# Two-layer mLSTM, convolution and gating mixer with attention and feed-forward blocks

A Trainium2 kernel in Tile, and a series of changes to it. Each change is traced through the code, then its result is given.

In each layer, `projections` multiplies the normalized activations by weight blocks on the TensorEngine, in split high and low parts, and the vector, scalar and GPSIMD engines finish the results. Work that can run beside the projections is written as generators in the lanes `convl`, `statel` and `modl`; `hook` emits a few steps of each lane between groups of matmuls, and a `drain` emits what is left. Each row of `yb` first holds the input of a `conv` generator, which sums 31 taps into `yc`, and is later overwritten in place by the `u` branch; `conv_post` normalizes and gates `yc` in place. Short-lived tiles share the five `t3` slots of the pool `PJ`. Data dependencies follow the order in which instructions are emitted, so the position of a pump or a drain decides which contents of a buffer a step reads.

## The inputs

The reference program's inputs, by name, type and shape:

~~~text
x: float32 [1, 512, 1024]
c: float32 [1, 1024]
ctx: float32 [1, 256, 1024]
c_ctx: float32 [1024]
w_mod: float32 [2, 1024, 6144]
b_mod: float32 [2, 6144]
norm1_g: float32 [2, 1024]
w_in: float32 [2, 1024, 3088]
b_in: float32 [2, 3088]
mlstm_g: float32 [2, 512]
sgu_ln_g: float32 [2, 256]
sgu_ln_b: float32 [2, 256]
sgu_w: float32 [2, 4, 128, 128]
sgu_b: float32 [2, 4, 128]
conv_w: float32 [2, 31, 256]
conv_b: float32 [2, 256]
conv_ln_g: float32 [2, 256]
conv_ln_b: float32 [2, 256]
w_out: float32 [2, 1024, 1024]
norm2_g: float32 [2, 1024]
w_gu: float32 [2, 1024, 5632]
w_down: float32 [2, 2816, 1024]
final_g: float32 [1024]
p_2: float32 [2, 1, 512, 256]
a_w_in_2: float32 [1, 1024, 10240]
a_w_out_2: float32 [1, 1024, 1024]
b_w_in_2: float32 [1, 1024, 2304]
b_sinks_2: float32 [1, 16]
b_w_out_2: float32 [1, 1024, 1024]
c_w_in_2: float32 [0, 1024, 3632]
c_w_ck_2: float32 [0, 32, 64, 64]
c_w_cv_2: float32 [0, 32, 64, 64]
c_pos_2: float32 [0, 32, 64]
c_w_out_2: float32 [0, 1024, 1024]
ln_g_2: float32 [2, 1024]
ln_b_2: float32 [2, 1024]
ple_w_proj_2: float32 [2, 256, 1024]
ple_w_gate_2: float32 [2, 1024, 1024]
~~~

## The kernel

This version passes the check below. Parts that the changes do not touch are left out, as marked.

~~~python
from contextlib import ExitStack
import numpy as np
import concourse.bass as bass
import concourse.tile as tile
from concourse import mybir
F32 = mybir.dt.float32
F32R = mybir.dt.float32r
AF = mybir.ActivationFunctionType
ALU = mybir.AluOpType
AX = mybir.AxisListType
D = 1024
EPS = 1e-6
LN_EPS = 1e-5
ALPHA = 4.0 ** 0.25
KSCALE = 128.0 ** -0.5
GELU_C = 1.5957691216057308
SEGS_XC = [(0, 512), (512, 256)]
SEGS_X = [(0, 512)]
HID = 22
GROUPS = [list(range(0, 8)), list(range(8, 16)), list(range(16, 22))]
FCH = [4, 5, 0, 1, 2, 3]
BCH = [5, 4, 3, 2, 1, 0]
C_K, C_Q, C_CG, C_CA, C_U, C_O, C_MG, C_CW, C_CB, C_LG, C_LB = 0, 4, 8, 10, 12, 14, 18, 22, 84, 86, 88
NPCOL = 90
R_V0, R_V1, R_SV, R_SG, R_SB, NPROW = 0, 264, 528, 784, 1040, 1296
class Lane:
    def __init__(self):
        self.q = []
    def add(self, g):
        self.q.append(g)
    def pump(self, n):
        while n > 0 and self.q:
            try:
                next(self.q[0])
                n -= 1
            except StopIteration:
                self.q.pop(0)
    def drain(self):
        self.pump(1 << 30)
class Pending:
    def __init__(self):
        self.q = []
    def add(self, key, f):
        self.q.append((key, f))
    def keep(self, n):
        while len(self.q) > n:
            self.q.pop(0)[1]()
    def upto(self, key):
        while self.q and self.q[0][0] <= key:
            self.q.pop(0)[1]()
def emit(ctx, tc, a, out, dump=None):
    nc = tc.nc
    cnt = [0]
    def nm(s):
        cnt[0] += 1
        return f"{s}_{cnt[0]}"
    def opened(name, side="left", **kw):
        cm = tc.tile_pool(name=nm(name), bufs=1, side=side, reuse_waits="tile", **kw)
        pool = cm.__enter__()
        return cm, pool
    def close(p):
        p[0].__exit__(None, None, None)
    def T(pool, shape, tag, dt=F32, bufs=None):
        p = pool[1] if isinstance(pool, tuple) else pool
        kw = {} if bufs is None else {"bufs": bufs}
        return p.tile(list(shape), dt, name=nm(tag), tag=tag, **kw)
    cpool = ctx.enter_context(tc.tile_pool(name="const", bufs=1))
    sm = ctx.enter_context(tc.tile_pool(name="sm", bufs=2))
    wp = ctx.enter_context(tc.tile_pool(name="wp", bufs=2))
    w6 = ctx.enter_context(tc.tile_pool(name="w6", bufs=6))
    dr = ctx.enter_context(tc.tile_pool(name="dr", bufs=1, space=bass.MemoryType.DRAM))
    PS = {}
    def psum(mm_bufs, tr_bufs):
        for k in ("md", "tr", "mm"):
            if k in PS:
                close(PS[k])
        for k, b in (("mm", mm_bufs), ("tr", tr_bufs), ("md", 8 - mm_bufs - tr_bufs)):
            cm = tc.tile_pool(name=nm("ps_" + k), bufs=b, space=bass.MemoryType.PSUM, reuse_waits="tile")
            PS[k] = (cm, cm.__enter__())
    V, S, G, PE = nc.vector, nc.scalar, nc.gpsimd, nc.tensor
    ld = nc.sync.dma_start
    def mmt():
        return T(PS["mm"], [128, 512], "mm")
    def trt():
        return T(PS["tr"], [128, 512], "tr")
    def mdt():
        return T(PS["md"], [128, 512], "md")
    def act(o, i, f, **kw):
        return S.activation(o, i, f, **kw)
    def tt(o, x, y, op, e=None):
        return (e or V).tensor_tensor(out=o, in0=x, in1=y, op=op)
    def stt(o, x, s, y, op0, op1):
        V.scalar_tensor_tensor(out=o, in0=x, scalar=s, in1=y, op0=op0, op1=op1)
    def ts(o, x, s1, op0, s2=None, op1=None, e=None):
        if op1 is None:
            (e or V).tensor_scalar(out=o, in0=x, scalar1=s1, scalar2=None, op0=op0)
        else:
            (e or V).tensor_scalar(out=o, in0=x, scalar1=s1, scalar2=s2, op0=op0, op1=op1)
    MUL, ADD, SUB, MAX, MIN, POW = ALU.mult, ALU.add, ALU.subtract, ALU.max, ALU.min, ALU.pow
    def mm(o, l, r, start, stop, **kw):
        PE.matmul(o, lhsT=l, rhs=r, start=start, stop=stop, **kw)
    def noop():
        pass
    psum(4, 3)
    cT = cpool.tile([128, 8, 2], F32, name="cT")
    ld(cT, a["cT"])
    ident = cpool.tile([128, 128], F32, name="ident")
    triu = cpool.tile([128, 128], F32, name="triu")
    tril = cpool.tile([128, 128], F32, name="tril")
    def load_consts():
        for i, t in enumerate((ident, triu, tril)):
            ld(t, a["cst"][:, 128 * i:128 * i + 128])
    nhalf = cpool.tile([128, 8], F32, name="nhalf")
    G.memset(nhalf, -0.5)
    lncol = cpool.tile([128, 5, 8], F32, name="lncol")
# ... lines 116 to 126 left out
    def split(hi, lo, src, e=None):
        i = act(hi, src, AF.Copy)
        return i.ins, tt(lo, src, hi.bitcast(F32), SUB, e).ins
    def rstd_of(o, ms, eps, e_scale=None):
        n = ms.shape[1]
        v = T(sm, [128, n], "rv")
        if e_scale is None:
            ts(v, ms, eps, ADD)
        else:
            ts(v, ms, e_scale, MUL, eps, ADD)
        tt(o, v, nhalf[:, 0:n], POW, e=G)
# ... lines 138 to 149 left out
    def fm(wb, m0, H, segs):
        pss = [mmt()[:, 0:n] for (_, n) in segs]
        fm_into(pss, wb, m0, H, segs)
        return pss
    def fm_pair(wb, H, segs):
        pss = [[mmt()[:, 0:n] for (_, n) in segs] for _ in range(2)]
        for i, (o, n) in enumerate(segs):
            for q in range(0, n, 256):
                pend.upto((o + q) // 128 + 3)
                for m in range(2):
                    fm_into([pss[m][i][:, q:q + 256]], wb, 128 * m, H, [(o + q, 256)])
        return pss
    def tmj(lhs, wb, n0, n, ps):
        hi, lo = wb
        nk = hi.shape[1]
        for kc in range(nk):
            lh, ll = lhs(kc)
            mm(ps, lh, hi[:, kc, n0:n0 + n], kc == 0, False)
            mm(ps, lh, lo[:, kc, n0:n0 + n], False, False)
            mm(ps, ll, hi[:, kc, n0:n0 + n], False, kc == nk - 1)
# ... lines 170 to 186 left out
    def tok_lhs(H, t0):
        Hh, Hl = H
        return lambda kc: (Hh[:, kc, t0:t0 + 128], Hl[:, kc, t0:t0 + 128])
    def bcast_row(t, src_row):
        ld(t, src_row.partition_broadcast(128))
    csg = cpool.tile([128, 8, 2], F32, name="csg")
    act(csg, cT, AF.Sigmoid)
    cact = cpool.tile([128, 8, 32], F32, name="cact")
# ... lines 195 to 225 left out
    def mod_start(pool, pool2, fill):
        pss = [mdt()[:, 0:256], mmt()[:, 0:256]]
        for kc in range(8):
            for w in range(2):
# ... lines 230 to 233 left out
                for j in range(4):
                    mm(pss[w][32 * j:32 * j + 32, :], cact[:, kc, :], wm[:, 256 * j:256 * j + 256], kc == 0, kc == 7,
                       tile_position=(0, 32 * j))
            fill.pump(1)
        rows = T(pool, [128, 2, 256], "mrow")
        bm = T(pool, [128, 3, 256], "mbs")
# ... lines 240 to 252 left out
    def mcol(l, what, r):
        t = modc[l][what]
        return lambda kc: t[:, kc % 2, kc // 2, r:r + 1]
    def lcol(i):
        return lambda kc: lncol[:, i, kc:kc + 1]
# ... lines 258 to 261 left out
    def behind(es="AV"):
        st = ExitStack()
        for e in es:
            st.enter_context(tc.issue_after(lasts[e]))
        return st
# ... lines 267 to 278 left out
                pm = pt[:, 128 * m:128 * m + 128]
                if i == 0:
                    act(t32[:, m, :], pm, AF.Identity, scale=A(kc), bias=B(kc) if B else 0.0)
                elif B:
                    ts(t32[:, m, :], pm, A(kc), MUL, B(kc), ADD)
                else:
                    ts(t32[:, m, :], pm, A(kc), MUL)
            lasts["A"], lasts["VG"[i]] = split(H[0][:, 4 * i:4 * i + 4, t0:t0 + 128],
                                               H[1][:, 4 * i:4 * i + 4, t0:t0 + 128], t32, e=(V, G)[i])
    def sq_part(pool, ss, xt, n):
        jk = T(pool, [128, 256], "jk", bufs=2)
        act(jk, xt[:, 256 * n:256 * n + 256], AF.Square, scale=1.0 / 32.0, accum_out=ss[:, n:n + 1])
    def rms(pool, ss, rs=None):
        ms = ss
        if ss.shape[1] > 1:
            ms = T(sm, [128, 1], "ms")
            V.tensor_reduce(out=ms, in_=ss, axis=AX.X, op=ADD)
        if rs is None:
            rs = T(sm, [128, 1], "rs")
        rstd_of(rs, ms, EPS)
        dg = T(pool, [128, 128], "dg", bufs=2)
        ts(dg, ident, rs, MUL)
        return rs, dg
    def blocks(xt):
        return lambda kc: xt[:, 128 * kc:128 * kc + 128]
    def sst():
        return T(sm, [128, 4], "ss", bufs=6)
    def to_T(src, H, t0):
        for i in range(2):
            pt = trt()
            for m in range(4):
                PE.transpose(pt[:, 128 * m:128 * m + 128], src(4 * i + m), ident)
            pv = pt.rearrange("p (m t) -> p m t", m=4)
            split(H[0][:, 4 * i:4 * i + 4, t0:t0 + 128], H[1][:, 4 * i:4 * i + 4, t0:t0 + 128], pv)
    def halloc(pool, n):
        return T(pool, [128, 8, n], "Hh", F32R), T(pool, [128, 8, n], "Hl", F32R)
    pp = T(dr, [2, 4, 128, D], "pp")
    def p_proj(l, pT, ph, pl, stage):
        ld(pT, a["pT"][l])
        split(ph, pl, pT)
        wb = wblock(a["ple_p"][l], 2, 1024)
        for t in range(4):
            for n in range(2):
                ps = mmt()
                tmj(tok_lhs((ph, pl), 128 * t), wb, 512 * n, 512, ps)
                st = stage()
                act(st, ps, AF.Copy)
                ld(pp[l, t, :, 512 * n:512 * n + 512], st)
                yield
    xs = {}
    def scratch(k, n):
        xs[k] = T(dr, [n, 128, D], k)
        return xs[k]
    convl = Lane()
    statel = Lane()
    def projections(l, MIX, H, hook):
        last = l == 1
        segs = SEGS_X if last else SEGS_XC
        TT_ = 512 if last else 768
        allch = [0, 1, 2, 3, 4, 5]
        r = {}
        v = [T(MIX, [128, 4, 129], "v", bufs=6) for _ in allch]
        yc = T(MIX, [128, 2, TT_], "yc")
        yb = T(MIX, [128, 2, TT_], "yb")
        og = T(MIX, [128, 4, TT_], "og")
        pcol = T(MIX, [128, NPCOL], "pcol")
        kb = T(MIX, [128, 4], "kb")
        PJ = opened("pj", MIX[2])
        prow = T(PJ, [128, R_SV], "prow", bufs=1)
        col = lambda i: pcol[:, i:i + 1]
        def t3(n=768, dt=F32):
            return T(PJ, [128, n], "t3", dt, bufs=5)
        def win(i):
            return wblock(a["w_in"][l, i], 8, 256)
        gt = T(sm, [128, 6, 16], "gt", bufs=1)
        wbs = [wblock(a["w_vg"][l, b], 8, 264) for b in range(2)]
        bcast_row(prow, a["prow"][l, 0:R_SV])
        ld(pcol, a["pcol"][l])
        for c in allch:
            pend.upto(c + 2)
            for b in range(2):
                ps = mmt()
                tmj(tok_lhs(H, 128 * c), wbs[b], 0, 264, ps[:, 0:264])
                ro = (R_V0, R_V1)[b]
                tt(v[c][:, 2 * b:2 * b + 2, 0:128], ps[:, 0:256].rearrange("p (h d) -> p h d", h=2),
                   prow[:, ro:ro + 256].rearrange("p (h d) -> p h d", h=2), ADD)
                tt(gt[:, c, 8 * b:8 * b + 8], ps[:, 256:264], prow[:, ro + 256:ro + 264], ADD)
            G.memset(v[c][:, :, 128:129], 1.0)
            hook(0)
        pend.upto(9)
        kT = T(MIX, [128, 4, 768], "kT")
        qT = T(MIX, [128, 4, TT_], "qT")
        gates(l, gt, r, t3)
        for m in range(2):
            wb = win(4 + m)
            sg = t3()
            for p, (o, n) in zip(fm(wb, 0, H, segs), segs):
                act(sg[:, o:o + n], p, AF.Sigmoid, bias=col(C_CG + m), scale=1.0)
            hook(1)
            y = yb[:, m, :]
            for p, (o, n) in zip(fm(wb, 128, H, segs), segs):
                stt(y[:, o:o + n], p, col(C_CA + m), sg[:, o:o + n], ADD, MUL)
            convl.add(conv(m, y, yc[:, m, :], col, last, PJ))
            hook(1)
        ts(kb, pcol[:, C_K:C_K + 4], KSCALE, MUL)
        for b in range(2):
            wb = win(b)
            for m in range(2):
                h = 2 * b + m
                for p, (o, n) in zip(fm(wb, 128 * m, H, SEGS_XC), SEGS_XC):
                    act(kT[:, h, o:o + n], p, AF.Identity, scale=KSCALE, bias=kb[:, h:h + 1])
                hook(1)
        statel.add(states(l, kT, v, t3, r))
        for b in range(2):
            wb = win(2 + b)
            for m in range(2):
                h = 2 * b + m
                for p, (o, n) in zip(fm(wb, 128 * m, H, segs), segs):
                    act(qT[:, h, o:o + n], p, AF.Identity, bias=col(C_Q + h), scale=1.0)
                hook(1)
        convl.drain()
        conv_post(yc, col, TT_, t3)
        wb = win(7)
        for m in range(2):
            u, t1 = yb[:, m, :], t3()
            for p, (o, n) in zip(fm(wb, 128 * m, H, segs), segs):
                act(u[:, o:o + n], p, AF.Identity, bias=col(C_U + m), scale=1.0)
            gelu(u, t1[:, 0:TT_])
            hook(1)
        wb = win(6)
        nch = TT_ // 128
        prow = T(PJ, [128, NPROW - R_SV], "prow", bufs=1)
        bcast_row(prow, a["prow"][l, R_SV:NPROW])
        sgu = t3()
        ld(sgu, a["sgu"][l])
        sguw = sgu[:, 0:512].rearrange("p (g q) -> p g q", g=4)
        sgub = sgu[:, 512:768].rearrange("p (m q) -> p m q", m=2)
        sv = {}
        for c in range(nch):
            ps = mmt()
            tmj(tok_lhs(H, 128 * c), wb, 0, 256, ps[:, 0:256])
            hook(2)
            xx = t3(512)
            tt(xx[:, 0:256], ps[:, 0:256], prow[:, 0:256], ADD)
            gelu(xx[:, 0:256], xx[:, 256:512])
            if c % 3 == 0:
                svt = t3()
            o = svt[:, 256 * (c % 3):256 * (c % 3) + 256]
            row_ln(o, xx[:, 0:256], 256, EPS, prow[:, 256:512], prow[:, 512:768])
            sv[c] = o
        ogw = {}
        def og_piece(h):
            if h % 2 == 0:
                ogw[0] = win(8 + h // 2)
            for p, (o, n) in zip(fm(ogw[0], 128 * (h % 2), H, segs), segs):
                act(og[:, h, o:o + n], p, AF.Identity, bias=col(C_O + h), scale=1.0)
            if h == 3:
                act(og, og, AF.Sigmoid)
        og_piece(0)
        og_piece(1)
        for m in range(2):
            pss = [mmt()[:, 0:n] for (_, n) in segs]
            for c in range(nch):
                p = pss[c // 4]
                o = 128 * (c % 4)
                for g in range(2):
                    mm(p[64 * g:64 * g + 64, o:o + 128], sv[c][:, 64 * (2 * m + g):64 * (2 * m + g) + 64],
                       sguw[:, 2 * m + g, :], True, True, tile_position=(0, 64 * g))
            for p, (o, n) in zip(pss, segs):
                ybv = yb[:, m, o:o + n]
                mixed = t3(n)
                tt(mixed.rearrange("p (c t) -> p c t", t=128), p.rearrange("p (c t) -> p c t", t=128),
                   sgub[:, m, None, :].to_broadcast([128, n // 128, 128]), ADD)
                tt(ybv, ybv, mixed, MUL, e=G)
        statel.drain()
        close(PJ)
        r["og_piece"] = og_piece
        r.update(pcol=pcol, v=v, kT=kT, qT=qT, yc=yc, yb=yb, og=og, T=TT_)
        return r
    def gelu(x, t):
        act(t, x, AF.Square)
        ts(t, t, 0.044715, MUL, 1.0, ADD)
        tt(t, t, x, MUL, e=G)
        act(t, t, AF.Sigmoid, scale=GELU_C)
        tt(x, x, t, MUL, e=G)
    def row_ln(o, x, n, eps, g, b):
        st = T(sm, [128, 6], "bst")
        V.bn_stats(out=st, in_=x)
        mv = T(sm, [128, 2], "mv")
        V.bn_aggr(out=mv, in_=st)
        rs = T(sm, [128, 1], "rs")
        rstd_of(rs, mv[:, 1:2], eps)
        if g is None:
            ts(o, x, mv[:, 0:1], SUB, rs, MUL)
        else:
            stt(o, x, mv[:, 0:1], g, SUB, MUL)
            stt(o, o, rs, b, MUL, ADD)
    def conv(m, y, o, col, last, PJ):
        w = lambda j: col(C_CW + 31 * m + j)
        ts(o, y[:, 0:o.shape[1]], w(15), MUL, col(C_CB + m), ADD)
        yield
        for j in range(31):
            d = j - 15
            if d == 0:
                continue
            lo_, hi_ = max(0, -d), max(0, d)
            if m == 0:
                ov = o[:, 0:512].rearrange("p (r c) -> p r c", c=64)
                yv = y[:, 0:512].rearrange("p (r c) -> p r c", c=64)
                ov = ov[:, :, lo_:64 - hi_]
                stt(ov, yv[:, :, hi_:64 - lo_], w(j), ov, MUL, ADD)
            elif abs(d) <= 7:
                ov = o[:, 64 * lo_:512 - 64 * hi_]
                stt(ov, y[:, 64 * hi_:512 - 64 * lo_], w(j), ov, MUL, ADD)
            if not last:
                n = 256 - abs(d)
                ov = o[:, 512 + lo_:768 - hi_]
                yv = y[:, 512 + hi_:768 - lo_]
                if m == 1:
                    ct = T(PJ, [128, 256], "ct", bufs=1)
                    tt(ct[:, 0:n], yv, w(j).to_broadcast([128, n]), MUL, e=G)
                    tt(ov, ov, ct[:, 0:n], ADD, e=G)
                else:
                    stt(ov, yv, w(j), ov, MUL, ADD)
            yield
    def conv_post(yc, col, TT_, t3):
        for c2 in range(TT_ // 256):
            nt = t3(512)
            for i in range(2):
                t0 = 256 * c2 + 128 * i
                pt = trt()
                for m in range(2):
                    PE.transpose(pt[:, 128 * m:128 * m + 128], yc[:, m, t0:t0 + 128], ident)
                row_ln(nt[:, 256 * i:256 * i + 256], pt[:, 0:256], 256, EPS, None, None)
            pb = trt()
            for i in range(2):
                for m in range(2):
                    PE.transpose(pb[:, 256 * m + 128 * i:256 * m + 128 * i + 128],
                                 nt[:, 256 * i + 128 * m:256 * i + 128 * m + 128], ident)
            sg = t3(512)
            for m in range(2):
                o = yc[:, m, 256 * c2:256 * c2 + 256]
                act(o, pb[:, 256 * m:256 * m + 256], AF.Identity, scale=col(C_LG + m), bias=col(C_LB + m))
                act(sg[:, 256 * m:256 * m + 256], o, AF.Sigmoid)
                tt(o, o, sg[:, 256 * m:256 * m + 256], MUL, e=G)
    def gates(l, gt, r, t3):
        gpl = t3(432).rearrange("p (j d e) -> p j d e", j=6, d=2)
        gpi = t3(432).rearrange("p (j d e) -> p j d e", j=6, d=2)
        G.memset(gpl, 0.0)
        G.memset(gpi, 0.0)
        gv = gt.rearrange("p c (d two h) -> p c d two h", d=2, two=2)
        f = gv[:, :, :, 1, :]
        sh = [128, 6, 2, 4]
        ax = T(sm, sh, "ga", bufs=1)
        act(ax, f, AF.Abs)
        u = T(sm, sh, "gu", bufs=1)
        act(u, ax, AF.Exp, scale=-1.0)
        w = T(sm, sh, "gw", bufs=1)
        ts(w, u, 1.0, ADD)
        lw = T(sm, sh, "glw", bufs=1)
        act(lw, w, AF.Ln)
        rw = T(sm, sh, "grw", bufs=1)
        V.reciprocal(out=rw, in_=w)
        wm = T(sm, sh, "gwm", bufs=1)
        ts(wm, w, -1.0, ADD)
        tt(wm, u, wm, SUB)
        tt(wm, wm, rw, MUL)
        tt(lw, lw, wm, ADD)
        lf = T(sm, sh, "glf", bufs=1)
        ts(lf, f, 0.0, MIN)
        tt(lf, lf, lw, SUB)
# ... lines 550 to 564 left out
        M = T(w6, [36, 6, 128], "w")
# ... lines 566 to 597 left out
        W = T(w6, [36, 6, 128], "w")
# ... lines 599 to 609 left out
        ld(edb.rearrange("p d h e j -> p (d h e j)"),
           bass.AP(tensor=edd.tensor, offset=edd.offset, ap=[[0, 128], [1, 96]]))
        for d in range(2):
            p = slice(32 * d, 32 * d + 4)
            ld(mwd[d, :, :, 0, :], M[p])
            ld(mwd[d, :, :, 1, :], W[p])
        E = T(w6, [36, 6, 128], "w")
        tt(E, br, M, ADD)
        act(E, E, AF.Exp, scale=-1.0)
        pe_ = trt()
        for j in range(6):
            PE.transpose(pe_[:, 36 * j:36 * j + 36], E[:, j, :], ident[0:36, 0:36])
        ecol = T(cpool, [128, 6, 36], "ecol")
        V.tensor_copy(ecol, pe_[:, 0:216].rearrange("p (j e) -> p j e", j=6))
        ksc = T(cpool, [128, 2, 5, 4], "ksc")
        ev = edb[:, :, :, 0, :].rearrange("p d h j -> p d j h")
        tt(ksc[:, 0, 0:2], gcol[:, 0, 4:6], ev[:, 0, 0:2], SUB)
        tt(ksc[:, 0, 2:5], gcol[:, 0, 0:3], ev[:, 0, 2:5], SUB)
        tt(ksc[:, 1], gcol[:, 1, 5:0:-1], ev[:, 1, 0:5], SUB)
        act(ksc, ksc, AF.Exp)
        r.update(gcol=gcol, ecol=ecol, mwd=mwd, edb=edb, ksc=ksc)
    def states(l, kT, v, t3, r):
        edb = r["edb"]
        C = {}
        r["C"] = C
        for j in range(5):
            ct = T(w6, [128, 2, 4, 129], "w")
            for d, c in enumerate((FCH[j], BCH[j])):
                pk = trt()
                for h in range(4):
                    PE.transpose(pk[:, 128 * h:128 * h + 128], kT[:, h, 128 * c:128 * c + 128], ident)
                kt = t3(512)
                act(kt, pk, AF.Copy)
                vs = t3(516)
                vv = vs.rearrange("p (h e) -> p h e", h=4)
                tt(vv, v[c], r["ksc"][:, d, j, :, None].to_broadcast([128, 4, 129]), MUL)
                yield
                pcs = [trt() for _ in range(2)]
                for h in range(4):
                    mm(pcs[h // 2][:, 129 * (h % 2):129 * (h % 2) + 129], kt[:, 128 * h:128 * h + 128], vv[:, h, :],
                       True, True)
                for h in range(4):
                    pc = pcs[h // 2][:, 129 * (h % 2):129 * (h % 2) + 129]
                    if j == 0:
                        act(ct[:, d, h, :], pc, AF.Copy)
                    else:
                        stt(ct[:, d, h, :], C[j - 1][:, d, h, :], edb[:, d, h, 1, j:j + 1], pc, MUL, ADD)
                yield
            C[j] = ct
    def mlstm_out(RT, c, r, ydone):
        gcol, ecol, mwd = r["gcol"], r["ecol"], r["mwd"]
        kT, qT, v, og = r["kT"], r["qT"], r["v"], r["og"]
        cs = slice(128 * c, 128 * c + 128)
        js = [FCH.index(c), BCH.index(c)]
        t2 = lambda: T(RT, [128, 4, 128], "t2", bufs=9)
        mb, wb = [None, None], [None, None]
        for d in range(2):
            base = mwd[d, :, js[d], 0, :]
            mb[d] = t2()
            ld(mb[d], bass.AP(tensor=mwd.tensor, offset=base.offset, ap=[[0, 128], [1536, 4], [1, 128]]))
            if js[d] > 0:
                wb[d] = t2()
                ld(wb[d], bass.AP(tensor=mwd.tensor, offset=base.offset + 128, ap=[[0, 128], [1536, 4], [1, 128]]))
        for d in range(2):
            tt(mb[d], mb[d], r["late"][d][:, None, :].to_broadcast([128, 4, 128]), ADD)
            for h in range(4):
                act(mb[d][:, h, :], mb[d][:, h, :], AF.Exp, bias=gcol[:, d, c, h:h + 1], scale=-1.0)
            if js[d] > 0:
                tt(wb[d], qT[:, :, cs], wb[d], MUL, e=G)
        yield
        pS = trt()
        for h in range(4):
            mm(pS[:, 128 * h:128 * h + 128], kT[:, h, cs], qT[:, h, cs], True, True)
        for d in range(2):
            tt(mb[d], pS.rearrange("p (h t) -> p h t", h=4), mb[d], MUL)
        yield
        hacc = t2()
        for d in range(2):
            j = js[d]
            pn = [mmt() for _ in range(2)]
            for h in range(4):
                o = pn[h // 2][:, 129 * (h % 2):129 * (h % 2) + 129]
                mm(o, mb[d][:, h, :], v[c][:, h, :], True, j == 0)
                if j > 0:
                    mm(o, wb[d][:, h, :], r["C"][j - 1][:, d, h, :], False, True)
            den = T(sm, [128, 4], "den")
            for i in range(2):
                o, nq = den[:, 2 * i:2 * i + 2], pn[i][:, 0:258].rearrange("p (h e) -> p h e", h=2)[:, :, 128]
                stt(o, nq, -1.0, ecol[:, j, 32 * d + 2 * i:32 * d + 2 * i + 2], MUL, MAX)
                tt(o, nq, o, MAX)
            V.reciprocal(out=den, in_=den)
            dst = hacc if d == 0 else mb[0]
            for i in range(2):
                tt(dst[:, 2 * i:2 * i + 2, :], pn[i][:, 0:258].rearrange("p (h e) -> p h e", h=2)[:, :, 0:128],
                   den[:, 2 * i:2 * i + 2, None].to_broadcast([128, 2, 128]), MUL)
            if d == 1:
                tt(hacc, hacc, dst, ADD, e=G)
        yield
        ss = T(sm, [128, 4], "hss")
        jk = mb[0]
        for h in range(4):
            act(jk[:, h, :], hacc[:, h, :], AF.Square, accum_out=ss[:, h:h + 1])
        rs = T(sm, [128, 4], "hrs")
        rstd_of(rs, ss, EPS, 1.0 / 128.0)
        tt(hacc, hacc, rs[:, :, None].to_broadcast([128, 4, 128]), MUL)
        yield
        pt = trt()
        for h in range(4):
            PE.transpose(pt[:, 128 * h:128 * h + 128], hacc[:, h, :], ident)
        for h in range(4):
            stt(og[:, h, cs], pt[:, 128 * h:128 * h + 128], r["pcol"][:, C_MG + h:C_MG + h + 1], og[:, h, cs], MUL, MUL)
        ydone(c)
        yield
    def layer(l, H1, hside, oside, x_in, nn, mix_mods, ffn_mods):
        last = l == 1
        segs = SEGS_X if last else SEGS_XC
        chs = [0, 1, 2, 3] if last else [0, 1, 2, 3, 4, 5]
        TT_ = 128 * len(chs)
        def hook(kind):
            if kind == 1:
                convl.pump(5)
                statel.pump(3)
                modl.pump(2)
            else:
                convl.pump(3)
                statel.pump(2)
                modl.pump(1 if kind == 2 else 2)
        MIX = (MIX0 if l == 0 else opened("mix", oside)) + (oside,)
        r = projections(l, MIX, H1[1], hook)
        modl.drain()
        RT = opened("rt", oside)
        r["late"] = []
        for m in (triu, tril):
            t = T(RT, [128, 128], f"late{len(r['late'])}")
            ts(t, m, -1e30, MUL, 1e30, ADD)
            r["late"].append(t)
        for m in mix_mods:
            modl.add(mod_gen(*m))
        if last:
            PP = opened("ppj", oside)
            pts = [T(PP, [128, 2, 512], "pT", dt, bufs=3) for dt in (F32, F32R, F32R)]
            fill.add(p_proj(1, *pts, lambda: T(RT, [128, 512], "t2", bufs=9)))
        Y = []
        def open_y():
            close(H1[0])
            YP = opened("yp", hside)
            Y.extend((YP, T(YP, [128, 8, TT_], "Yh", F32R), T(YP, [128, 8, TT_], "Yl", F32R)))
        def ysplit(src, k0, k1, sl, e=None):
            split(Y[1][:, k0:k1, sl], Y[2][:, k0:k1, sl], src[:, :, sl], e)
        def out_proj(Y, wb, c, ps):
            cs = slice(128 * c, 128 * c + 128)
            tmj(lambda kc: (Y[0][:, kc, cs], Y[1][:, kc, cs]), wb, 0, 256, ps)
        def ydone(c):
            ysplit(r["og"], 4, 8, slice(128 * c, 128 * c + 128))
        gens = [mlstm_out(RT, c, r, ydone) for c in chs]
        nstage = 5
        ne = 3 if last else 4
        early = {}
        for t in range(len(gens) + nstage - 1):
            if t == 4:
                open_y()
                early["wb"] = wblock(a["w_out"][l, 0], 8, 256)
                early["ps"] = T(w6, [128, 4, 256], "w")
            for i in reversed(range(nstage)):
                if 0 <= t - i < len(gens):
                    next(gens[t - i], None)
                if t >= 4:
                    modl.pump(1)
            if t >= 3:
                fill.pump(2)
            if t in (1, 3):
                r["og_piece"](2 + t // 2)
            elif 0 <= t - 4 < len(chs):
                c = chs[t - 4]
                s = slice(128 * c, 128 * c + 128)
                ysplit(r["yb"], 0, 2, s, G)
                ysplit(r["yc"], 2, 4, s, G)
                if c < ne:
                    ps = mmt()[:, 0:256]
                    out_proj(Y[1:], early["wb"], c, ps)
                    act(early["ps"][:, c, :], ps, AF.Copy)
        fill.drain()
        if last:
            close(PP)
        close(RT)
        close(MIX)
        YP, Yh, Yl = Y
        modl.drain()
        H2p = opened("h2", oside)
        H2 = halloc(H2p, TT_)
        NP = opened("np", oside)
        OP = opened("op", oside)
        gb = []
        for q in range(1 if last else 2):
            t = T(OP, [128, D], "g1", bufs=2)
            bcast_row(t, gd[l][0, q])
            gb.append(t)
        xt = {}
        for c in chs:
            xt[c] = T(w6, [128, D], "w")
            ld(xt[c], x_in(c))
        def resid(pool, c, n, ps, g):
            tmp = T(pool, [128, 256], "ot", bufs=3)
            sl = slice(256 * n, 256 * n + 256)
            tt(tmp, ps, g[:, sl], MUL)
            tt(xt[c][:, sl], xt[c][:, sl], tmp, ADD, e=G)
        ss = {}
        wbo = {0: early["wb"]}
        first = [c for c in chs if c < ne]
        rest = [c for c in chs if c >= ne]
        for n, cc in ((0, first), (1, first), (0, rest), (1, rest), (2, chs), (3, chs)):
            if n not in wbo:
                wbo[n] = wblock(a["w_out"][l, n], 8, 256)
            wb = wbo[n]
            for c in cc:
                if n or c >= ne:
                    ps = mmt()[:, 0:256]
                    out_proj((Yh, Yl), wb, c, ps)
                else:
                    ps = early["ps"][:, c, :]
                if n == 3:
                    pend.keep(1)
                resid(OP, c, n, ps, gb[c // 4])
                if n == 0:
                    ss[c] = sst()
                sq_part(OP, ss[c], xt[c], n)
                if n == 3:
                    dg = rms(NP, ss[c])[1]
                    pend.add(c, lambda dg=dg, c=c: finish_T(NP, blocks(xt[c]), dg, H2, 128 * c, mcol(l, SC2, c // 4),
                                                            mcol(l, SH2, c // 4)))
        close(YP)
        close(OP)
        if dump:
            x1 = scratch(f"x1_{l}", len(chs))
            for c in chs:
                ld(x1[c], xt[c])
            dump(f"x1_{l}", x1)
        FP = opened("ffn", hside)
        g2 = []
        MP = opened("mp", oside)
        for m in ffn_mods:
            modl.add(mod_gen(*m, pool=MP))
        H1n = None
        for gi, grp in enumerate(GROUPS):
            acts = {}
            for jj in grp:
                with behind("AV" if jj == 1 else ""):
                    wb = wblock(a["w_gu"][l, jj], 8, 256)
                ah = T(FP, [128, TT_], "ah", F32R, bufs=8)
                al = T(FP, [128, TT_], "al", F32R, bufs=8)
                if jj == 0:
                    pg, pu = fm_pair(wb, H2, segs)
                else:
                    pg = fm(wb, 0, H2, segs)
                    pu = fm(wb, 128, H2, segs)
                modl.pump(1 if last else 6)
                sg = T(FP, [128, TT_], "sg", bufs=2)
                for p, (o, n) in zip(pg, segs):
                    act(sg[:, o:o + n], p, AF.Sigmoid)
# ... lines 869 to 873 left out
            if gi == 0:
                modl.drain()
                close(MP)
                close(NP)
# ... lines 878 to 906 left out
    JK = opened("jk", "left")
# ... lines 908 to 931 left out
    MS = opened("ms", "right")
    pT = T(MIX0, [128, 2, 512], "yc")
    phl = T(MIX0, [128, 2, 2, 512], "og", F32R)
    fill.add(p_proj(0, pT, phl[:, 0], phl[:, 1], lambda: T(MIX0, [128, 512], "v", bufs=6)))
    mod_start(MS, MIX0, fill)
    fill.drain()
    close(MS)
    def modulate(c):
        A, B = mcol(0, SC1, c // 4), mcol(0, SH1, c // 4)
        sl = slice(128 * c, 128 * c + 128)
        for i in range(2):
            xv = xT[c][:, 4 * i:4 * i + 4, :]
            for m in range(4):
                kc = 4 * i + m
                ts(xv[:, m, :], xv[:, m, :], A(kc), MUL, B(kc), ADD)
            split(H1[0][:, 4 * i:4 * i + 4, sl], H1[1][:, 4 * i:4 * i + 4, sl], xv, e=(V, G)[i])
# ... lines 948 to 952 left out
    def open1(side):
        p = opened("h1", side)
        H = halloc(p, 768)
        nt = opened("nt", side)
        return p, H, nt
    def chunk1(h, c, xt, ss):
        ld(x2[c], xt)
        dg = rms(h[2], ss)[1]
        pend.add(c, lambda: finish_T(h[2], blocks(xt), dg, h[1], 128 * c, mcol(1, SC1, c // 4), mcol(1, SH1, c // 4)))
        if c == 5:
            pend.add(c, lambda: close(h[2]))
# ... lines 964 to 969 left out
    rsf = cpool.tile([128, 4], F32, name="rsf")
    def openf(side):
        OG3.append(opened("og3", side))
        o3.extend(T(OG3[0], [128, 512], f"o3_{i}") for i in range(8))
        p = opened("ha", side)
        H = halloc(p, 512)
        nt = opened("nt", side)
        return p, H, nt
    def chunkf(h, c, xt, ss):
        ld(xf[c], xt)
        dg = rms(h[2], ss, rsf[:, c:c + 1])[1]
        def rest():
            finish_T(h[2], blocks(xt), dg, h[1], 128 * c, lcol(0), None)
            if c == 3:
                close(h[2])
        pend.add(c, rest)
# ... lines 986 to 1005 left out
        def __init__(self, AT, c, qs, kf, vf, mask, band, st, sink=None):
            self.__dict__.update(AT=AT, c=c, qs=qs, kf=kf, vf=vf, mask=mask, band=band, st=st, sink=sink)
            self.lay, self.ets = {}, {}
# ... lines 1009 to 1059 left out
        def pv(self):
            pso = mdt()
            for b in range(4):
                kbs = [kb for (r, bb, kb) in self.ets if bb == b and r == 0]
                for i, kb in enumerate(kbs):
                    for r in range(2):
                        mm(pso[64 * r:64 * r + 64, 128 * b:128 * b + 128], self.vf(r, kb), self.ets[r, b, kb],
                           i == 0, i == len(kbs) - 1, tile_position=(0, 64 * r))
            return pso
    def z_silu(ps, o):
        act(o, ps, AF.Sigmoid)
        tt(o, ps, o, MUL)
    def post_attention(i, Y, w_out, xin, sideh, norm=None):
        HP = opened("hp", sideh)
        H = halloc(HP, 512)
        PO = opened("po", sideh)
# ... lines 1076 to 1108 left out
        def affine(c):
            with behind("G"):
                tt(xt[c], xt[c], lg, MUL, e=G)
            tt(xt[c], xt[c], lb, ADD)
        return HP, H, PO, xt, affine
    def bank4(c):
        return mmt() if c < 3 else mdt()
    def embed_gate(i, H, PO, xt, affine, done, early):
        def pre(c, n, kh):
            pend.upto(c + 2)
            if (n, kh) == (0, 1):
                pend.upto(9)
                affine(c)
# ... lines 1122 to 1144 left out
    HA = h[1]
    A2 = opened("a2", "left")
    AT = opened("at", "left")
# ... lines 1148 to 1167 left out
            def f():
                if b == 0:
                    wb[2] = wblock(a["a_in"][g, Q, 2], 8, 256)
                    d["v"] = T(A2, [128, 4, 256], "vb", bufs=2)
                ps = mmt()[:, 0:256]
                tk = slice(128 * b, 128 * b + 128) if g == 0 else slice(b, 512, 4)
                pend.upto(b + 2)
                tmj(lambda kc: (HA[0][:, kc, tk], HA[1][:, kc, tk]), wb[2], 0, 256, ps)
                act(d["v"][:, b, :], ps, AF.Copy)
# ... lines 1177 to 1182 left out
        def mk(c):
            if len(prs) <= c:
                mask = am[:, 0:256] if g == 0 else am[:, 128 * (g + 1):128 * (g + 2)]
                st = [quad["st"][:, g, k, 2 * c:2 * c + 2, :] for k in range(2)]
                prs.append(Pair(A2, c, d[0], lambda r: d[1][64 * r:64 * r + 64, c, :],
                                lambda r, kb: d["v"][:, kb, 64 * (2 * c + r):64 * (2 * c + r) + 64], mask, g == 0, st))
            return prs[c]
        def sc(c, r):
            return lambda: mk(c).scores(r)
        def tr(c, r):
            return lambda: mk(c).trans(r)
# ... lines 1194 to 1294 left out
    Y = []
    def split_y(pr):
        y = (T(YP, [128, 512], f"Yh{pr}", F32R), T(YP, [128, 512], f"Yl{pr}", F32R))
        split(y[0], y[1], o3[pr])
        Y.append(y)
    weave([a_z(pr) for pr in (0, 1, 2, 3)], prev + late)
    close(AT)
    YP = opened("yp", "left")
# ... lines 1303 to 1320 left out
    WX = opened("wx", "left")
    early = wblock(a["ple_g"][0, 0, 1], 4, 512, WX)
    HBp = opened("hb", "left")
    HB = halloc(HBp, 512)
    def done_a(c, n, t):
        if n == 3:
            ld(x4[c], t)
            to_T(lambda kc: t[:, 128 * kc:128 * kc + 128], HB, 128 * c)
# ... lines 1329 to 1333 left out
    OB = opened("ob", "right")
    o3 = [T(OB, [128, 512], f"ob_{i}") for i in range(8)]
    A2 = opened("a2", "right")
    Y = []
    AT = opened("at", "left")
# ... lines 1339 to 1366 left out
    def b_q(Q, m, d):
        def f():
            if m == 0:
                d["w"] = wblock(a["b_q"][Q], 8, 256)
                d["p"] = fm(d["w"], 0, HB, SEGS_X)[0]
            else:
                p2 = fm(d["w"], 128, HB, SEGS_X)[0]
                d["q"] = T(AT, [128, 2, 512], "qs", bufs=2)
                rope(AT, d["p"], p2, cs, False, d["q"])
        return f
# ... lines 1377 to 1397 left out
        def pv(c):
            def f():
                act(o3[2 * Q + c], prs[c].pv(), AF.Copy)
            return f
        def stats():
            rl = T(S2, [128, 4, 4], "brl", bufs=2)
            V.reciprocal(out=rl, in_=st[:, 1])
            p3 = trt()
            for b in range(4):
                PE.transpose(p3[0:4, 128 * b:128 * b + 128], rl[:, :, b], ident)
            row = T(A2, [128, 512], "sb", bufs=4)[0:4, :]
            V.tensor_copy(row, p3[0:4, :])
            ld(rd[Q], row)
        def fin(c):
            def f():
                pr = 2 * Q + c
                cb = T(A2, [128, 512], "cb", bufs=2)
                for r in range(2):
                    ld(cb[64 * r:64 * r + 64], rd[Q, 2 * c + r].partition_broadcast(64))
                tt(o3[pr], o3[pr], cb, MUL)
                tt(o3[pr], o3[pr], zw[pr], MUL, e=(V if Q == 3 else G))
            return f
# ... lines 1420 to 1435 left out
    YP = opened("yp", "right")
# ... lines 1437 to 1446 left out
    def done_b(c, n, t):
        ld(out[c][:, 256 * n:256 * n + 256], t[:, 256 * n:256 * n + 256])
    close(YP)
    close(A2)
    WX = opened("wx", "right")
# ... lines 1452 to 1460 left out
def _blk(w, cols):
    m = w[:, cols]
    k = m.shape[0] // 128
    return np.ascontiguousarray(m.reshape(k, 128, len(cols)).transpose(1, 0, 2)).reshape(128, k * len(cols))
def _rng(o, n):
    return list(range(o, o + n))
def _half(heads, half):
    return [64 * h + 32 * half + i for h in heads for i in range(32)]
def pack(inp):
# ... lines 1470 to 1482 left out
    a["cs"] = np.stack([np.tile(np.cos(ang).T, (4, 1)), np.tile(np.sin(ang).T, (4, 1))], 1).astype(np.float32)
# ... lines 1484 to 1522 left out
    def n2(w):
        h = w.shape[0] // 2
        return np.stack([np.stack([_blk(w[h * k:h * k + h], _rng(512 * n, 512)) for k in range(2)]) for n in range(2)])
# ... lines 1526 to 1553 left out
def kernel(**inputs):
# ... lines 1555 to 1558 left out
    for name, x in pack(inputs).items():
        arrays[f"in_{name}_dram"] = x
        args[name] = nc.dram_tensor(f"in_{name}_dram", x.shape, mybir.dt.from_np(x.dtype), kind="ExternalInput").ap()
    out = nc.dram_tensor("out_0_dram", (4, 128, D), F32, kind="ExternalOutput").ap()
# ... lines 1563 to 1568 left out
~~~

## The check

Each version is built for the chip and then run in the instruction-level simulator with its race detector on. The run must end, and the outputs must be finite and agree with the reference within bounds. A version can fail by a data race (a PSUM bank conflict among them), a semaphore race, a deadlock, NaN or inf, wrong values, a read of memory that it has not written, or a refusal by the build. The simulator fills memory that was never written with NaN and refuses most reads of bytes that still belong to an earlier tile. Tile gives a tile its slot at its first write; tiles of one tag take their slots in the order in which the code first writes them, while other ready work may be reordered; a deadlock over slots is found when the kernel is built.

## Change 1, to the kernel above

~~~diff
--- before.py
+++ after.py
@@ -417,7 +417,6 @@
         for c in range(nch):
             ps = mmt()
             tmj(tok_lhs(H, 128 * c), wb, 0, 256, ps[:, 0:256])
-            hook(2)
             xx = t3(512)
             tt(xx[:, 0:256], ps[:, 0:256], prow[:, 0:256], ADD)
             gelu(xx[:, 0:256], xx[:, 256:512])
@@ -727,12 +726,12 @@
         TT_ = 128 * len(chs)
         def hook(kind):
             if kind == 1:
-                convl.pump(5)
+                convl.pump(6)
                 statel.pump(3)
                 modl.pump(2)
             else:
                 convl.pump(3)
-                statel.pump(2)
+                statel.pump(1)
                 modl.pump(1 if kind == 2 else 2)
         MIX = (MIX0 if l == 0 else opened("mix", oside)) + (oside,)
         r = projections(l, MIX, H1[1], hook)
~~~

The change removes `hook(2)` from the loop over `sv`, raises the `convl` pump of `hook(1)` to six, and lowers the other `statel` pump to one. Two things are to be checked: whether the `states` steps left for `statel.drain()` get their `t3` slots and complete `C` before `mlstm_out` reads it, and whether the `conv` steps pumped earlier read only `yb` rows already written.

`states` has 20 steps. Six `hook(1)` calls after `statel.add`, at three steps, emit 18, so `kt` and `vs` are both consumed when the `sv` loop starts. That loop holds at most `sgu`, two `svt` tiles and one `xx`, four of five slots. `statel.drain()` emits steps 19 and 20 after the last readers of `sv` and `sgu` and before `close(PJ)`, so `kt` and `vs` get slots. It pumps to `StopIteration`, which passes `C[j] = ct` for `j` 4. `mlstm_out` reads up to `C[4]`, and its generators are advanced after `projections` returns. The lowered pump is now reached by `hook(0)` alone, which runs before `statel.add`. Any `modl` steps that the removed `hook(2)` would have emitted come from `modl.drain()` directly after `projections` returns.

`convl.add(conv(m, y, yc[:, m, :], col, last, PJ))` stands after the `stt` that fills row `m`, and that generator reads that row only, so a faster pump cannot reach an unwritten row. Eleven `hook(1)` calls at six allow 66 steps, and the two generators have 62. The lane is empty before `conv_post`, and the `u` loop overwrites `yb` after every tap has read it.

Verdict: it passes the check.

Result: the version passed the check.

## Change 2, to the kernel above

~~~diff
--- before.py
+++ after.py
@@ -396,8 +396,6 @@
                 for p, (o, n) in zip(fm(wb, 128 * m, H, segs), segs):
                     act(qT[:, h, o:o + n], p, AF.Identity, bias=col(C_Q + h), scale=1.0)
                 hook(1)
-        convl.drain()
-        conv_post(yc, col, TT_, t3)
         wb = win(7)
         for m in range(2):
             u, t1 = yb[:, m, :], t3()
@@ -405,6 +403,8 @@
                 act(u[:, o:o + n], p, AF.Identity, bias=col(C_U + m), scale=1.0)
             gelu(u, t1[:, 0:TT_])
             hook(1)
+        convl.drain()
+        conv_post(yc, col, TT_, t3)
         wb = win(6)
         nch = TT_ // 128
         prow = T(PJ, [128, NPROW - R_SV], "prow", bufs=1)
@@ -417,7 +417,6 @@
         for c in range(nch):
             ps = mmt()
             tmj(tok_lhs(H, 128 * c), wb, 0, 256, ps[:, 0:256])
-            hook(2)
             xx = t3(512)
             tt(xx[:, 0:256], ps[:, 0:256], prow[:, 0:256], ADD)
             gelu(xx[:, 0:256], xx[:, 256:512])
@@ -426,6 +425,7 @@
             o = svt[:, 256 * (c % 3):256 * (c % 3) + 256]
             row_ln(o, xx[:, 0:256], 256, EPS, prow[:, 256:512], prow[:, 512:768])
             sv[c] = o
+            hook(2)
         ogw = {}
         def og_piece(h):
             if h % 2 == 0:
@@ -732,7 +732,7 @@
                 modl.pump(2)
             else:
                 convl.pump(3)
-                statel.pump(2)
+                statel.pump(1)
                 modl.pump(1 if kind == 2 else 2)
         MIX = (MIX0 if l == 0 else opened("mix", oside)) + (oside,)
         r = projections(l, MIX, H1[1], hook)
~~~

The change moves `convl.drain()` and `conv_post` after the loop that computes `u`, moves `hook(2)` to the end of the `sv` loop body, and lowers its `statel` pump to one. Two things are to be checked: whether `t3` has slots for `kt` and `vs` held across `sv` iterations, and whether each `conv` step reading `yb` is emitted before `u` overwrites that row.

After the `u` loop `statel` stands at 18 steps, with no `kt` or `vs` held. The `hook(2)` that ends `c = 0` emits step 19, which writes both. While they wait, `sgu`, the first `svt` and the `xx` of `c = 1` are also live: five tiles in five slots. The next `hook(2)` emits step 20 and frees two before `c = 3` takes the second `svt`. The slots suffice.

`conv` has 31 steps per row. The eleven `hook(1)` calls from the first `convl.add` to the end of the `qT` loop, at five steps, emit 55, so row 0 is finished before `u` takes it. The hook after row 0 makes 60. Row 1 is then at 29 of 31, lacking `j` 29 and 30, with `d` 14 and 15.

`act(u[:, o:o + n], p, AF.Identity, bias=col(C_U + m), scale=1.0)` and `gelu` now overwrite row 1, and only the following hook emits the two taps. In layer 0 they execute `yv = y[:, 512 + hi_:768 - lo_]` on gelu values, so columns from 512 of `yc` are wrong. Those context chunks feed layer 1's keys, values and states, and so the output.

Verdict: it gives wrong values.

Result: the version gave wrong values.

~~~text
output 0 (1, 512, 1024): relative error 2.698e-02 (under 2e-2 is asked for); farthest at (0, 508, 384): -0.3538113832473755 for 0.6315757632255554
~~~

## Change 3, on top of change 1

~~~diff
--- before.py
+++ after.py
@@ -396,8 +396,6 @@
                 for p, (o, n) in zip(fm(wb, 128 * m, H, segs), segs):
                     act(qT[:, h, o:o + n], p, AF.Identity, bias=col(C_Q + h), scale=1.0)
                 hook(1)
-        convl.drain()
-        conv_post(yc, col, TT_, t3)
         wb = win(7)
         for m in range(2):
             u, t1 = yb[:, m, :], t3()
@@ -405,6 +403,8 @@
                 act(u[:, o:o + n], p, AF.Identity, bias=col(C_U + m), scale=1.0)
             gelu(u, t1[:, 0:TT_])
             hook(1)
+        convl.drain()
+        conv_post(yc, col, TT_, t3)
         wb = win(6)
         nch = TT_ // 128
         prow = T(PJ, [128, NPROW - R_SV], "prow", bufs=1)
@@ -726,7 +726,7 @@
         TT_ = 128 * len(chs)
         def hook(kind):
             if kind == 1:
-                convl.pump(6)
+                convl.pump(4)
                 statel.pump(3)
                 modl.pump(2)
             else:
~~~

The change moves `convl.drain()` and `conv_post` after the loop that computes `u`, and lowers the `convl` pump of `hook(1)` from six to four. Two things are to be checked: whether the `conv` steps pumped before each `u` write include every step that reads that row of `yb`, and whether the `t3` tiles of `conv_post` find slots at the new position.

Both `conv` generators together have 62 steps, 31 per row. Eleven `hook(1)` calls lie between the first `convl.add` and the end of the `qT` loop; at four steps they emit 44, all of row 0 and 13 of row 1. `u` overwrites row 0 safely. The hook after it brings row 1 to 17 steps: the centre tap, `j` 0 to 14, and `j` 16.

`u` then overwrites `yb[:, 1, :]` while 14 taps, `j` 17 to 30, are still to come. The next hook emits four and the moved `convl.drain()` ten, all reading the gelu output as `y`. For `d` 2 to 7 the line `stt(ov, y[:, 64 * hi_:512 - 64 * lo_], w(j), ov, MUL, ADD)` accumulates these into the first 512 columns in both layers; in layer 0 all 14 also spoil columns from 512.

At the new position `statel` has made 18 steps and holds no `kt` or `vs`, and `t1` has been read, so `nt` and `sg` find slots. `conv_post` therefore runs, but normalizes wrong sums, which `ysplit` passes to `out_proj`.

Verdict: it gives wrong values.

Result: the version gave wrong values.

~~~text
output 0 (1, 512, 1024): relative error 4.861e-01 (under 2e-2 is asked for); farthest at (0, 59, 478): 0.8599740862846375 for -2.949580430984497
~~~
